# A change to a kernel

A Trainium2 kernel in Tile for eight cores. Each change is traced through the code before it is run; then its result is given, and at the end why.

## The inputs

From the reference program:

~~~python
D_MODEL = 1024
BATCH = 1
SEQ = 256
DEPTH = 2
HEAD_DIM = 64
HY_WIDTH = D_MODEL // 2
HY_ORDER = 2
HY_FILT_HIDDEN = 64
HY_POS_BANDS = 16
HY_EMB = 1 + 2 * HY_POS_BANDS
HY_FAST_DECAY_PCT = 0.3
HY_SLOW_DECAY_PCT = 1.5
HY_DECAY_TARGET = 1e-2
WINDOWS = (128, 512, 2048)
DILATIONS = (1, 4, 16)
N_GROUPS = 3
HEADS_PER_GROUP = 4
N_ATT_HEADS = N_GROUPS * HEADS_PER_GROUP
ATT_WIDTH = N_ATT_HEADS * HEAD_DIM
ATT_OUT = HEADS_PER_GROUP * HEAD_DIM
REL_BUCKETS = 32
REL_MAX_DISTANCE = 1024
D_FF = (8 * D_MODEL // 3) // 128 * 128
N_BRANCH = 2
IN_WIDTH = 3 * HY_WIDTH + 3 * ATT_WIDTH
EPS = 1e-6
NEG = -1e30
kernel_name = "hybrid_hyena_dilated_attn_macaron"
_first_inputs = setup_float32
_narrow_inputs = setup_float32
~~~

The reference program's inputs, by name, type and shape, before any split over the cores:

~~~text
x: bfloat16 [1, 256, 1024]
rel_bias: bfloat16 [32, 12]
ffn1_norm: bfloat16 [2, 1024]
ffn1_w_gate: bfloat16 [2, 1024, 2688]
ffn1_w_up: bfloat16 [2, 1024, 2688]
ffn1_w_down: bfloat16 [2, 2688, 1024]
mix_norm: bfloat16 [2, 1024]
w_in: bfloat16 [2, 1024, 3840]
w_gate: bfloat16 [2, 1024, 2048]
b_gate: bfloat16 [2, 2048]
hy_conv_w: bfloat16 [2, 3, 1536]
hy_conv_b: bfloat16 [2, 1536]
hy_filt_w1: bfloat16 [2, 33, 64]
hy_filt_b1: bfloat16 [2, 64]
hy_filt_w2: bfloat16 [2, 64, 64]
hy_filt_b2: bfloat16 [2, 64]
hy_filt_w3: bfloat16 [2, 64, 2048]
hy_skip: bfloat16 [2, 2, 512]
q_norm: bfloat16 [2, 64]
k_norm: bfloat16 [2, 64]
w_hy_proj: bfloat16 [2, 512, 1024]
w_at_proj: bfloat16 [2, 256, 1024]
w_out: bfloat16 [2, 1024, 1024]
ffn2_norm: bfloat16 [2, 1024]
ffn2_w_gate: bfloat16 [2, 1024, 2688]
ffn2_w_up: bfloat16 [2, 1024, 2688]
ffn2_w_down: bfloat16 [2, 2688, 1024]
~~~

## The kernel

This version passes the check below. Parts that the changes do not touch are left out, as marked.

~~~python
import math
import numpy as np
import concourse.bass as bass
from concourse import mybir
A3 = ("core_a", "core_b", "hbm")
BF = mybir.dt.bfloat16
F16 = mybir.dt.float16
F32 = mybir.dt.float32
AF = mybir.ActivationFunctionType
OP = mybir.AluOpType
AX = mybir.AxisListType
EPS = 1e-6
NEG = -1e30
ASC = 2.0 ** -6
GSC = 2.0 ** -5
def input_shard_spec():
    return {
        "ffn1_w_gate": (None, None, A3), "ffn1_w_up": (None, None, A3), "ffn1_w_down": (None, A3, None),
        "ffn2_w_gate": (None, None, A3), "ffn2_w_up": (None, None, A3), "ffn2_w_down": (None, A3, None),
        "w_hy_proj": (None, None, A3), "w_at_proj": (None, None, A3), "w_out": (None, None, A3),
    }
def _perm():
    return np.concatenate([np.arange(0, 256, 2), np.arange(1, 256, 2)])
def _bucket(rel):
    rel = np.asarray(rel)
    n = np.abs(rel)
    nf = np.maximum(n, 1).astype(np.float32)
    large = 8 + (np.log(nf / np.float32(8)) / np.float32(math.log(128.0)) * np.float32(8)).astype(np.int32)
    large = np.minimum(large, 15)
    return np.where(rel > 0, 16, 0) + np.where(n < 8, n, large)
def _constants():
# ... lines 32 to 45 left out
    fwd = fw.reshape(2, 128, 4, 128).transpose(1, 0, 2, 3)
# ... lines 47 to 57 left out
    eye = np.eye(128, dtype=np.float32)
# ... lines 59 to 67 left out
    return dict(msk=msk.astype(np.float16), zT=zT, dec=np.ascontiguousarray(dec2.astype(np.float16)),
                fwd=np.ascontiguousarray(fwd.astype(np.float16)), inv=np.ascontiguousarray(inv.astype(np.float16)),
                oh=np.ascontiguousarray(oh.reshape(33, 1280)).astype(np.float16),
                eye=np.ascontiguousarray(np.stack([eye, up, dn], 1)).astype(np.float16))
def kernel(tc, ins, outs):
    nc = tc.nc
    out = outs[0]
    pid = nc.partition_id()
    par = pid % 2
    omp = (pid + 1) % 2
    hd = pid // 2
    cst = {k: nc.inline_tensor(v, name="cst_" + k) for k, v in _constants().items()}
    V, S, G, T, SY = nc.vector, nc.scalar, nc.gpsimd, nc.tensor, nc.sync
    with tc.sbuf_pool(name="pers", bufs=1) as P, tc.sbuf_pool(name="work", bufs=2) as W, \
            tc.psum_pool(name="ps", bufs=8) as PSP, tc.tile_pool(name="dr", bufs=1, space=bass.MemoryType.DRAM) as DR:
        su_cm = tc.sbuf_pool(name="setup", bufs=1)
        SU = su_cm.__enter__()
        def ps(shape, dt=F32):
            return PSP.tile(shape, dt, name="ps", tag="ps")
        loads = []
        def load(out, in_, lag=3):
            ins_ = SY.dma_start(out=out, in_=in_)
            if len(loads) >= lag and len(loads) > 12:
                tc.add_manual_dep(ins_.ins, loads[-lag].name,
                                  mybir.DependencyInfo(mybir.DependencyClass.Sync, mybir.DependencyReason.DATA), reason="pace")
            loads.append(ins_.ins)
        S.preload_act_table_set("silu_and_others")
        nhalf = P.tile([128, 1], F32, name="nhalf")
        V.memset(nhalf[:], -0.5)
        def RSQ(o, i):
            G.tensor_tensor(o, i, nhalf[:].to_broadcast(list(i.shape)), OP.pow)
        xt = SU.tile([128, 2, 1024], BF, name="xt")
        xo = SU.tile([128, 2, 128], BF, name="xo")
        xsrc = ins["x"][0].rearrange("(i b) f -> i b f", b=2)
        for b in range(2):
            SY.dma_start(out=xt[:, b], in_=xsrc[:, b])
        eyes = P.tile([128, 3, 128], F16, name="eyes")
        SY.dma_start(out=eyes[:], in_=cst["eye"][:])
        eye, sup, sdn = eyes[:, 0, :], eyes[:, 1, :], eyes[:, 2, :]
        rows = SU.tile([64, 128], BF, name="rows")
        V.memset(rows[:], 0.0)
# ... lines 109 to 115 left out
        FW = {}
        for l in range(2):
            for n in ("ffn1", "ffn2"):
# ... lines 119 to 121 left out
                FW[n, l] = (P.tile([128, 8, 2, 336], BF, name=f"{n}gu{l}"), P.tile([128, 2, 1024], BF, name=f"{n}da{l}"),
                            P.tile([80, 1024], BF, name=f"{n}db{l}"))
        def load_gu(n, l, split):
            gu = FW[n, l][0]
            for j, w in enumerate(("gate", "up")):
                src = ins[f"{n}_w_{w}"][l].rearrange("(k p) f -> p k f", p=128)
                st = 8 // split
                for q in range(split):
                    load(gu[:, q * st:(q + 1) * st, j, :], src[:, q * st:(q + 1) * st])
        def load_d(n, l, split):
            gu, da, db = FW[n, l]
            d = ins[f"{n}_w_down"][l]
            if split == 1:
                load(da[:], d[0:256, :].rearrange("(j p) f -> p j f", p=128))
            else:
                for j in range(2):
                    load(da[:, j], d[j * 128:(j + 1) * 128, :])
            load(db[:], d[256:336, :])
        wi = [P.tile([128, 8, 768], BF, name=f"wi{l}") for l in range(2)]
        wgt = [P.tile([128, 8, 256], BF, name=f"wgt{l}") for l in range(2)]
        why = [P.tile([64, 8, 128], BF, name=f"why{l}") for l in range(2)]
        wat = [P.tile([64, 4, 128], BF, name=f"wat{l}") for l in range(2)]
        wo = [P.tile([128, 8, 128], BF, name=f"wo{l}") for l in range(2)]
        def load_wi(l, idx):
            src = ins["w_in"][l].rearrange("(k p) f -> p k f", p=128)
            cols = []
            for t in (0, 1, 2):
                cols.append((t * 512, pid * 64))
            for (t, g) in ((1, 0), (2, 0), (0, 0), (0, 1), (0, 2), (1, 1), (1, 2), (2, 1), (2, 2)):
                cols.append((1536 + t * 768 + g * 256, hd * 64))
            for i in idx:
                base, dyn = cols[i]
                load(wi[l][:, :, i * 64:(i + 1) * 64], src[:, :, base:base + 512 if i < 3 else base + 256][:, :, bass.ds(dyn, 64)])
        def load_wg(l):
            gsrc = ins["w_gate"][l].rearrange("(k p) f -> p k f", p=128)
            for t in range(2):
                for q in range(2):
                    load(wgt[l][:, q * 4:q * 4 + 4, t * 128:(t + 1) * 128],
                         gsrc[:, q * 4:q * 4 + 4, t * 1024:(t + 1) * 1024][:, :, bass.ds(pid * 128, 128)])
        def load_wp(l):
            load(wat[l][:], ins["w_at_proj"][l].rearrange("(c p) f -> p c f", p=64))
            load(why[l][:], ins["w_hy_proj"][l].rearrange("(c p) f -> p c f", p=64))
            src = ins["w_out"][l].rearrange("(k p) f -> p k f", p=128)
            for q in range(2):
                load(wo[l][:, q * 4:q * 4 + 4], src[:, q * 4:q * 4 + 4])
# ... lines 167 to 175 left out
        msk = SU.tile([64, 6], F16, name="msk")
        SY.dma_start(out=msk[:], in_=cst["msk"][:, :, bass.ds(pid, 1)].rearrange("p j o -> p (j o)"))
        load(FW["ffn1", 0][0][:, :, 1, :], ins["ffn1_w_up"][0].rearrange("(k p) f -> p k f", p=128))
        zT = SU.tile([33, 256], F32, name="zT")
        load(zT[:], cst["zT"][:])
        w1b = SU.tile([33, 2, 64], BF, name="w1b")
        load(w1b[:], ins["hy_filt_w1"].rearrange("l k h -> k l h"), 6)
        w2b = SU.tile([128, 64], BF, name="w2b")
        load(w2b[:], ins["hy_filt_w2"].rearrange("l k h -> (l k) h"), 6)
        fb = SU.tile([128, 2], BF, name="fb")
# ... lines 186 to 188 left out
        oh = SU.tile([33, 1280], F16, name="oh")
        load(oh[:], cst["oh"][:], 6)
        tab = SU.tile([33, 3], BF, name="tab")
        V.memset(tab[32:33, :], NEG)
        load(tab[0:32, :], ins["rel_bias"].rearrange("r (g h) -> r g h", h=4)[:, :, bass.ds(hd, 1)], 6)
        w3b = SU.tile([128, 4, 64], BF, name="w3b")
        load(w3b[:], ins["hy_filt_w3"].rearrange("l k (q c) -> (l k) q c", q=4)[:, :, bass.ds(pid * 64, 64)], 6)
        dec = SU.tile([128, 4, 64], F16, name="dec")
        load(dec[:], cst["dec"].rearrange("p b d c -> p (b d) c")[:, :, bass.ds(pid * 64, 64)], 6)
        crow = SU.tile([1, 22, 64], BF, name="crow")
        cbrow = P.tile([1, 6, 64], BF, name="cbrow")
        load(crow[:, 0:18, :], ins["hy_conv_w"].rearrange("l a (t c) -> (l a t) c", t=3).unsqueeze(0)[:, :, bass.ds(pid * 64, 64)], 6)
        load(crow[:, 18:22, :], ins["hy_skip"].rearrange("l o c -> (l o) c").unsqueeze(0)[:, :, bass.ds(pid * 64, 64)], 6)
        load(cbrow[:], ins["hy_conv_b"].rearrange("l (t c) -> (l t) c", t=3).unsqueeze(0)[:, :, bass.ds(pid * 64, 64)], 6)
        load_wi(0, (3, 4, 0, 1, 2, 5, 6, 7, 8, 9, 10, 11))
        fwd = P.tile([128, 2, 4, 128], F16, name="fwd")
        load(fwd[:], cst["fwd"][:])
        inv = P.tile([128, 4, 256], F16, name="inv")
        load(inv[:], cst["inv"][:])
        load_wg(0)
        load_wp(0)
# ... lines 210 to 213 left out
        load_wi(1, (3, 4, 0, 1, 2, 5, 6, 7, 8, 9, 10, 11))
        load_wg(1)
        load_wp(1)
        ones = P.tile([128, 128], BF, name="ones")
        V.memset(ones[:], 1.0)
        onesd = P.tile([128, 1], BF, name="onesd")
        V.memset(onesd[:], 1.0 / 1024)
        eyeb = P.tile([128, 128], BF, name="eyeb")
        V.tensor_copy(eyeb[:], eye)
        pw = ps([128, 512])
        for n in range(11):
            T.matmul(pw[:], eyeb[:], xt[:, 0, 0:512], start=True, stop=True)
        hT = SU.tile([128, 2, 8, 128], F16, name="hT")
        h0s = []
        yg = P.tile([128, 2, 8, 128], F16, name="yg")
        for b in range(2):
            ss = SU.tile([128, 1], F32, name="ss0", bufs=2)
            S.activation(yg[:, b].bitcast(BF).rearrange("p r f -> p (r f)"), xt[:, b, :], AF.Square, accum_out=ss[:])
            V.tensor_scalar(ss[:], ss[:], 1.0 / 1024, EPS, OP.mult, OP.add)
            RSQ(ss[:], ss[:])
            h0 = SU.tile([128, 1024], F16, name="h0", bufs=2)
            V.tensor_scalar_mul(h0[:], xt[:, b, :], ss[:])
            h0s.append(h0)
        pcol = ps([128, 64], BF)
        T.transpose(pcol[:], rows[:], eyeb[0:64, 0:64])
        colv = P.tile([128, 64], F32, name="colv")
        V.tensor_copy(colv[:], pcol[:])
        g0 = colv[:, rowix["ffn1_norm", 0]:rowix["ffn1_norm", 0] + 8]
        for b in range(2):
            pt = ps([128, 8, 128], F16)
            for k in range(8):
                T.transpose(pt[:, k, :], h0s[b][:, k * 128:(k + 1) * 128], eye)
            V.tensor_tensor(hT[:, b, 0:6], pt[:, 0:6], g0[:, 0:6].unsqueeze(2).to_broadcast([128, 6, 128]), OP.mult)
            for k in (6, 7):
                S.activation(hT[:, b, k], pt[:, k], AF.Copy, scale=g0[:, k:k + 1])
        RS = 0.5 / ASC
        NS = 42
        xg = {i: P.tile([128, 2, 8, 128], F16, name=f"xg{i}") for i in range(1, 4)}
        xg[4], xg[5] = xg[1], xg[2]
        ssg = {i: P.tile([128, 2, 8], F32, name=f"ssg{i}") for i in range(1, 6)}
        a2 = {}
        for i in range(4):
            a2[i] = P.tile([128, 2, 8, 128], F16, name=f"a2{i}") if i < 2 else a2[i - 2]
        hyr = P.tile([64, 8, 256], F16, name="hyr")
        atr = P.tile([64, 8, 128], F16, name="atr")
        og = xg[3][:].bitcast(BF)
        shared = [t[:] for t in [xg[1], xg[2], xg[3]] + list(ssg.values()) + [a2[0], a2[1], hyr, atr, yg]]
        cc_cm = tc.collective(replica_groups=[list(range(8))], shared_outs=shared, sems=NS)
        cc = cc_cm.__enter__()
        nsem = [0]
        def bcast(dst, src, acq, **kw):
            s = cc.sems[nsem[0]]
            nsem[0] += 1
            inc = cc.remote_dma_broadcast_einops(dst, src, remote_sem=s, **kw)
            cc.wait_inc(s, inc, acquire=[acq])
        bgh = P.tile([128, 4], F32, name="bgh")
        gqk = P.tile([128, 2, 2], F32, name="gqk")
        gcur = P.tile([128, 5, 3], F32, name="gcur")
        xres = P.tile([128, 256], F32, name="xres")
        xrg = P.tile([128, 256], F32, name="xrg")
        def setup_cols():
            i0 = rowix["bg", 0]
            V.tensor_scalar_mul(bgh[:], colv[:, i0:i0 + 4], 0.5)
            for t, n in enumerate(("q_norm", "k_norm")):
                V.tensor_scalar_mul(gqk[:, :, t], colv[:, rowix[n]:rowix[n] + 2], 0.125 if t == 0 else 1.0)
            pown = ps([128, 6])
            sel = SU.tile([64, 128], BF, name="sel")
            V.tensor_copy(sel[:], rows[:])
            T.matmul(pown[:], sel[:], msk[:], start=True, stop=True)
            for q, sc in enumerate((GSC, GSC * RS, GSC * 0.5)):
                V.tensor_scalar_mul(gcur[:, :, q], pown[:, 0:5], sc)
            for b in range(2):
# ... lines 286 to 289 left out
        def send_x(i, b, pr, scale, q, wm=0):
            bs = slice(b * 128, (b + 1) * 128)
            x16 = W.tile([128, 128], F16, name="x16")
            V.scalar_tensor_tensor(x16[:], pr[:], gcur[:, i - 1, q:q + 1], xrg[:, bs], OP.mult, OP.add)
            bcast(xg[i][:, b], x16[:], xg[i][:, b], repeat="R p f -> S p R f")
            if wm:
                warm(x16[:], wm)
            V.scalar_tensor_tensor(xres[:, bs], pr[:], scale, xres[:, bs], OP.mult, OP.add)
            sq = W.tile([128, 128], BF, name="sq")
            S.activation(sq[:], xres[:, bs], AF.Square)
            pm = ps([128, 1])
            T.matmul(pm[:], sq[:], onesd[:], start=True, stop=True)
            sc = W.tile([128, 1], F32, name="sc")
            V.tensor_copy(sc[:], pm[:])
            bcast(ssg[i][:, b], sc[:], ssg[i][:, b], repeat="R p f -> S p (R f)")
            if i < 5:
                S.activation(xrg[:, bs], xres[:, bs], AF.Copy, scale=gcur[:, i, 0:1])
        def reduce_x(fi, b, i):
            pr = ps([128, 128])
            for R in range(8):
                T.matmul(pr[:], eye, a2[fi][:, b, R, :], start=(R == 0), stop=(R == 7))
            send_x(i, b, pr, RS, 1)
        def bcast_row(col, dst, mul):
            dgn = W.tile([128, 128], F16, name="dgn")
            V.tensor_scalar(dgn[:], eye, col, mul, OP.mult, OP.mult)
            pb = ps([128, 128])
            T.matmul(pb[:], ones[:], dgn[:], start=True, stop=True)
            V.tensor_copy(dst, pb[:])
        def norm_col(i, b):
            ms = W.tile([128, 1], F32, name="ms")
            V.reduce_sum(ms[:], ssg[i][:, b], AX.X)
            V.tensor_scalar(ms[:], ms[:], EPS, None, OP.add)
            RSQ(ms[:], ms[:])
            return ms
        BL = ((0, 128), (128, 128), (256, 80))
        class FF:
            def __init__(self, n, l, b, fi, rhs, norm=None):
                self.w = FW[n, l]
                self.b, self.fi, self.rhs, self.norm = b, fi, rhs, norm
                self.pg = {}
                self.rb = None
                self.act = W.tile([128, 3, 128], F16, name="act")
            def gu(self, j, qs=(0, 1)):
                o, m = BL[j]
                if j not in self.pg:
                    self.pg[j] = ps([128, 2, 128])
                pg = self.pg[j]
                for q in qs:
                    for k in range(8):
                        T.matmul(pg[0:m, q, :], self.w[0][:, k, q, o:o + m], self.rhs[:, k, :], start=(k == 0), stop=(k == 7))
            def col(self):
                self.ms = norm_col(*self.norm)
            def bc(self):
                self.rb = W.tile([128, 128], F32, name="rb")
                bcast_row(self.ms[:], self.rb[:], 1.0 / GSC)
            def acts(self, j):
                o, m = BL[j]
                pg, rb, act = self.pg[j], self.rb, self.act
                s = W.tile([128, 128], F16, name="s")
                if rb is None:
                    S.activation(s[0:m], pg[0:m, 0, :], AF.Silu)
                    V.scalar_tensor_tensor(act[0:m, j, :], pg[0:m, 1, :], ASC, s[0:m], OP.mult, OP.mult)
                else:
                    gr = W.tile([128, 128], F16, name="gr")
                    ur = W.tile([128, 128], F16, name="ur")
                    V.tensor_tensor(gr[0:m], pg[0:m, 0, :], rb[0:m], OP.mult)
                    S.activation(s[0:m], gr[0:m], AF.Silu)
                    V.scalar_tensor_tensor(ur[0:m], pg[0:m, 1, :], ASC, rb[0:m], OP.mult, OP.mult)
                    V.tensor_tensor(act[0:m, j, :], s[0:m], ur[0:m], OP.mult)
            def down(self):
                _, da, db = self.w
                act = self.act
                part = W.tile([128, 8, 128], F16, name="part")
                for hf in range(2):
                    pd = ps([128, 4, 128])
                    for o in range(4):
                        c = (hf * 4 + o) * 128
                        for j in range(2):
                            T.matmul(pd[:, o, :], da[:, j, c:c + 128], act[:, j, :], start=(j == 0), stop=False)
                        T.matmul(pd[:, o, :], db[:, c:c + 128], act[0:80, 2, :], start=False, stop=True)
                    if hf == 0:
                        S.activation(part[:, 0:4, :], pd[:], AF.Copy)
                    else:
                        V.tensor_copy(part[:, 4:8, :], pd[:])
                bcast(a2[self.fi][:, self.b], part[:], a2[self.fi][:, self.b], rearrange="R p S f -> S p R f")
        def table(name):
            tc.keep_in_program_order(S.preload_act_table_set(name))
        def warm(stat, n):
            pw = ps([128, 512])
            for _ in range(n):
                T.matmul(pw[0:stat.shape[1], :], stat, fwd[0:stat.shape[0], 0].rearrange("p a f -> p (a f)"), start=True, stop=True)
        cvw = [P.tile([128, 3, 192], F16, name=f"cw{l}") for l in range(2)]
        gt = P.tile([128, 2, 4, 256], F16, name="gt")
        bt = P.tile([128, 512], BF, name="bt")
        def filters():
            w1f = SU.tile([33, 2, 64], F32, name="w1f")
            V.tensor_copy(w1f[:], w1b[:])
            w2f = SU.tile([128, 64], F32, name="w2f")
            V.tensor_copy(w2f[:], w2b[:])
            fbf = SU.tile([128, 2], F32, name="fbf")
            V.tensor_copy(fbf[:], fb[:])
            MAG = 12582912.0
            def sin_of(pm, bias, dst):
                a = SU.tile([128, 256], F32, name="sa")
                nn = SU.tile([128, 256], F32, name="sn")
                V.tensor_scalar(a[:], pm[:], bias, None, OP.add)
                V.tensor_scalar(nn[:], a[:], 1.0 / (2 * math.pi), MAG, OP.mult, OP.add)
                V.tensor_scalar(nn[:], nn[:], MAG, -2 * math.pi, OP.subtract, OP.mult)
                V.tensor_tensor(a[:], a[:], nn[:], OP.add)
                V.tensor_scalar(a[:], a[:], 3.14159, -3.14159, OP.min, OP.max)
                S.activation(dst, a[:], AF.Sin)
# ... lines 401 to 403 left out
            h1 = SU.tile([128, 256], F32, name="h1")
# ... lines 405 to 410 left out
            h2 = SU.tile([128, 256], F16, name="h2")
            sin_of(pm2, fbf[:, 1:2], h2[:])
            yield
            kd = SU.tile([128, 2, 2, 2, 2, 64], F16, name="kd")
# ... lines 415 to 421 left out
            sqk = SU.tile([128, 2, 2, 2, 2, 64], BF, name="sqk")
# ... lines 423 to 425 left out
            for hf in range(2):
                n = 0
                for tb in range(2):
                    for d in range(2):
                        T.matmul(pss[:, hf:hf + 1], sqk[:, tb, d, hf].rearrange("p o c -> p (o c)"), ones[:, 0:1], start=(n == 0), stop=(n == 3))
                        n += 1
            rsc = SU.tile([128, 2], F32, name="rsc")
            V.tensor_scalar(rsc[:], pss[:], EPS, None, OP.add)
            RSQ(rsc[:], rsc[:])
            pmn = SU.tile([128, 2, 2, 256], F16, name="pmn")
            kf = kd[:].rearrange("p t d l o c -> p t d (l o c)")
            V.tensor_tensor(pmn[:, 0], kf[:, :, 0, :], kf[:, :, 1, :], OP.add)
            V.tensor_tensor(pmn[:, 1], kf[:, :, 0, :], kf[:, :, 1, :], OP.subtract)
            rs = SU.tile([128, 256], F32, name="rs")
            for hf in range(2):
                bcast_row(rsc[:, hf:hf + 1], rs[:, hf * 128:(hf + 1) * 128], 1.0 / 256)
            skb = SU.tile([128, 256], F32, name="skb")
            for n0, n1 in ((0, 512), (512, 1024), (1024, 1408)):
                pb = ps([128, 512])
                T.matmul(pb[:, 0:n1 - n0], ones[0:1, :], crow[:].rearrange("p a c -> p (a c)")[:, n0:n1], start=True, stop=True)
                for l in range(2):
                    a, e = max(n0, l * 576), min(n1, l * 576 + 576)
                    if a < e:
                        S.activation(cvw[l][:].rearrange("p a c -> p (a c)")[:, a - l * 576:e - l * 576], pb[:, a - n0:e - n0], AF.Copy)
                if n1 == 1408:
                    V.tensor_scalar_mul(skb[:], pb[:, 1152 - n0:1408 - n0], 1.0 / 256)
            yield
            for fbk in range(4):
                pf = ps([128, 256])
                ri = fbk // 2
                for tb in range(2):
                    T.matmul(pf[:], fwd[:, tb, fbk, :], pmn[:, ri, tb, :], start=(tb == 0), stop=(tb == 1))
                if ri == 0:
                    V.tensor_tensor(gt[:, 0, fbk, :], pf[:], rs[:], OP.mult)
                    V.tensor_tensor(gt[:, 0, fbk, :], gt[:, 0, fbk, :], skb[:], OP.add)
                    S.activation(gt[:, 0, fbk + 2, :], gt[:, 0, fbk, :], AF.Copy)
                else:
                    V.tensor_tensor(gt[:, 1, fbk - 2, :], pf[:], rs[:], OP.mult)
                    S.activation(gt[:, 1, fbk, :], gt[:, 1, fbk - 2, :], AF.Copy, scale=-1.0)
            yield
        def bias_table():
            trep = SU.tile([128, 1280], BF, name="trep")
            for n, (n0, n1, g) in enumerate(((0, 512, 0), (512, 768, 0), (768, 1024, 1), (1024, 1280, 2))):
                pb = ps([128, 512])
                T.matmul(pb[:, 0:n1 - n0], tab[:, g:g + 1].to_broadcast([33, 128]), oh[:, n0:n1], start=True, stop=True)
                if n % 2:
                    V.tensor_copy(trep[:, n0:n1], pb[:, 0:n1 - n0])
                else:
                    S.activation(trep[:, n0:n1], pb[:, 0:n1 - n0], AF.Copy)
            scr = DR.tile([128 * 1280], BF, name="scr")
            S.dma_start(out=scr[:].rearrange("(p f) -> p f", p=128), in_=trep[:])
            return scr
        def bias_load(scr):
            fl = scr[0:128 * 1279].rearrange("(i w) -> i w", w=1279)
            S.dma_start(out=bt[:, 0:256].rearrange("p (a w) -> p a w", a=2),
                        in_=fl[:, bass.ds(omp * 256 + 127, 512)].rearrange("p (a w) -> p a w", a=2)[:, :, 0:128])
            for c in (3, 4):
                S.dma_start(out=bt[:, (c - 1) * 128:c * 128], in_=fl[:, c * 256 + 127:c * 256 + 255])
        def mixer(l, i, MX, early):
            X = xg[i]
            wiw, wgw = wi[l], wgt[l]
            pkv = ps([128, 2, 128])
            phy = ps([128, 2, 192])
            def kvhy(b):
                for k in range(8):
                    T.matmul(pkv[:, b, :], X[:, b, k, :], wiw[:, k, 192:320], start=(k == 0), stop=(k == 7))
                for k in range(8):
                    T.matmul(phy[:, b, :], X[:, b, k, :], wiw[:, k, 0:192], start=(k == 0), stop=(k == 7))
            kvhy(0)
            early()
            xp = MX.tile([128, 8, 128], F16, name="xp", bufs=1)
            V.tensor_copy(xp[:], X[:, bass.ds(par, 1)].rearrange("p o k t -> p (o k) t"))
            kvhy(1)
            pow_ = ps([128, 448])
            for k in range(8):
                T.matmul(pow_[:], xp[:, k, :], wiw[:, k, 320:768], start=(k == 0), stop=(k == 7))
            mst = MX.tile([128, 2], F32, name="mst", bufs=1)
            V.reduce_sum(mst[:], ssg[i][:], AX.X)
            V.tensor_scalar(mst[:], mst[:], EPS, GSC * GSC, OP.add, OP.mult)
            rt = MX.tile([128, 2], F32, name="rt", bufs=1)
            S.activation(rt[:], mst[:], AF.Ln)
            S.activation(rt[:], rt[:], AF.Exp, scale=-0.5)
            mo = MX.tile([128, 2], F32, name="mo", bufs=1)
            V.tensor_copy(mo[:, 0:1], mst[:, bass.ds(par, 1)])
            V.tensor_copy(mo[:, 1:2], rt[:, bass.ds(par, 1)])
            eo = MX.tile([128, 3], F32, name="eo", bufs=1)
            V.tensor_scalar_mul(eo[:, 0:1], mo[:, 0:1], EPS)
            V.tensor_scalar_mul(eo[:, 1:3], mst[:], EPS)
            hp = MX.tile([128, 2, 192], F16, name="hp", bufs=1)
            for b in range(2):
                S.activation(hp[:, b, :], phy[:, b, :], AF.Copy, scale=rt[:, b:b + 1])
            qsq = MX.tile([128, 7, 64], F32, name="qsq", bufs=1)
            S.activation(qsq[:, 5:7, :], pkv[:, :, 0:64], AF.Square)
            S.activation(qsq[:, 0:5, :], pow_[:, 0:320].rearrange("p (h d) -> p h d", d=64), AF.Square)
            hw = MX.tile([128, 3, 2, 192], F16, name="hw", bufs=1)
            for tap in range(3):
                V.tensor_tensor(hw[:, tap], hp[:], cvw[l][:, tap:tap + 1, :].to_broadcast([128, 2, 192]), OP.mult)
            ssq = MX.tile([128, 7], F32, name="ssq", bufs=1)
            V.reduce_sum(ssq[:], qsq[:], AX.X)
            rq = MX.tile([128, 7], F32, name="rq", bufs=1)
            V.tensor_scalar(rq[:, 0:5], ssq[:, 0:5], 1.0 / 64, eo[:, 0:1], OP.mult, OP.add)
            V.scalar_tensor_tensor(rq[:, 5:7], ssq[:, 5:7], 1.0 / 64, eo[:, 1:3], OP.mult, OP.add)
            S.activation(rq[:], rq[:], AF.Ln)
            S.activation(rq[:], rq[:], AF.Exp, scale=-0.5)
            pgt = {}
            def gates(t):
                pg = ps([128, 2, 128])
                for b in range(2):
                    for k in range(8):
                        T.matmul(pg[:, b, :], wgw[:, k, t * 128:(t + 1) * 128], X[:, b, k, :], start=(k == 0), stop=(k == 7))
                pgt[t] = pg
            gates(1)
            pc = ps([128, 2, 192])
            for b in range(2):
                mats = [(eye, hw[:, 1, b]), (eye, hw[:, 2, 1] if b == 0 else hw[:, 0, 0]), (sup, hw[:, 0, 1]) if b == 0 else (sdn, hw[:, 2, 0])]
                T.matmul(pc[:, b, :], ones[0:1, :], cbrow[:, l * 3:l * 3 + 3].rearrange("p a c -> p (a c)"), start=True, stop=False)
                for n, (m, rr) in enumerate(mats):
                    T.matmul(pc[:, b, :], m, rr, start=False, stop=(n == 2))
            qk = MX.tile([128, 7, 64], F16, name="qk", bufs=1)
            V.tensor_tensor(qk[:, 5:7, :], pkv[:, :, 0:64], rq[:, 5:7].unsqueeze(2).to_broadcast([128, 2, 64]), OP.mult)
            V.tensor_tensor(qk[:, 0:5, :], pow_[:, 0:320].rearrange("p (h d) -> p h d", d=64), rq[:, 0:5].unsqueeze(2).to_broadcast([128, 5, 64]), OP.mult)
            pt = ps([64, 7, 128], F16)
            for j in (5, 6, 0, 1, 2, 3, 4):
                T.transpose(pt[:, j, :], qk[:, j, :], eye)
            hc = MX.tile([128, 2, 192], F16, name="hc", bufs=1)
            S.activation(hc[:], pc[:], AF.Copy)
            qt = MX.tile([64, 7, 128], F16, name="qt", bufs=1)
            V.tensor_scalar_mul(qt[:, 0:3, :], pt[:, 0:3, :], gqk[0:64, l, 0:1])
            S.activation(qt[:, 3:7, :], pt[:, 3:7, :], AF.Copy, scale=gqk[0:64, l, 1:2])
            psc = ps([128, 512])
            T.matmul(psc[:], eyeb[:], bt[:], start=True, stop=False, skip_group_check=True)
            z = hc[:, :, 0:64]
            def dft(z):
                pu = ps([128, 4, 64])
                for fbk in range(4):
                    for b in range(2):
                        T.matmul(pu[:, fbk, :], fwd[:, b, fbk, :], z[:, b, :], start=(b == 0), stop=(b == 1))
                return pu
            def mulf(pu, o):
                tt = MX.tile([128, 2, 4, 64], F16, name="tt", bufs=2)
                c0 = (l * 2 + o) * 64
                for n in range(2):
                    V.tensor_tensor(tt[:, n], pu[:], gt[:, n, :, c0:c0 + 64], OP.mult)
                return tt
            def idft(tt):
                pv = ps([128, 2, 64])
                for b in range(2):
                    bs = slice(b * 128, (b + 1) * 128)
                    n = 0
                    for tn in range(2):
                        for fbk in range(4):
                            fi = fbk if tn == 0 else (fbk + 2) % 4
                            T.matmul(pv[:, b, :], inv[:, fi, bs], tt[:, tn, fbk, :], start=(n == 0), stop=(n == 7))
                            n += 1
                return pv
            def gate(pv, o):
                zn = MX.tile([128, 2, 64], F16, name="zn", bufs=2)
                V.tensor_tensor(zn[:], pv[:], hc[:, :, 64 * (o + 1):64 * (o + 2)], OP.mult)
                return zn[:]
            pu = dft(z)
            T.matmul(psc[:, 0:256], qt[:, 0, :], qt[:, 5:7, :].rearrange("p a t -> p (a t)"), start=False, stop=False, skip_group_check=True)
            T.matmul(psc[:, 256:384], qt[:, 1, :], qt[:, 3, :], start=False, stop=False, skip_group_check=True)
            T.matmul(psc[:, 384:512], qt[:, 2, :], qt[:, 4, :], start=False, stop=True, skip_group_check=True)
            gates(0)
            vv = MX.tile([128, 4, 64], F16, name="vv", bufs=1)
            S.activation(vv[:, 2:4, :], pow_[:, 320:448].rearrange("p (h d) -> p h d", d=64), AF.Copy, scale=mo[:, 1:2])
            nm = MX.tile([128, 1], F32, name="nm", bufs=1)
            V.tensor_reduce(nm[:], psc[:], AX.X, OP.max, negate=True)
            pr = MX.tile([128, 512], F16, name="pr", bufs=1)
            den = MX.tile([128, 1], F32, name="den", bufs=1)
            S.activation(pr[:], psc[:], AF.Exp, bias=nm[:], accum_out=den[:])
            tt = mulf(pu, 0)
            V.reciprocal(den[:], den[:])
            dg = MX.tile([128, 128], F16, name="dg", bufs=1)
            V.tensor_scalar_mul(dg[:], eye, den[:])
            table("silu_and_others")
            for b in range(2):
                S.activation(vv[:, b, :], pkv[:, b, 64:128], AF.Copy, scale=rt[:, b:b + 1])
            rbm = MX.tile([128, 256], F32, name="rbm", bufs=1)
            for b in range(2):
                dgn = W.tile([128, 128], F16, name="dgn")
                V.tensor_scalar_mul(dgn[:], eye, rt[:, b:b + 1])
                pb = ps([128, 128])
                T.matmul(pb[:], ones[:], dgn[:], start=True, stop=True)
                V.tensor_copy(rbm[:, b * 128:(b + 1) * 128], pb[:])
            pv = idft(tt)
            ppt = ps([128, 4, 128])
            for j in range(4):
                T.matmul(ppt[:, j, :], pr[:, j * 128:(j + 1) * 128], dg[:], start=True, stop=True)
            z = gate(pv, 0)
            prt = MX.tile([128, 4, 128], F16, name="prt", bufs=1)
            S.activation(prt[:], ppt[:], AF.Copy)
            pu = dft(z)
            tt = mulf(pu, 1)
# ... lines 620 to 622 left out
            ya = MX.tile([64, 128], F16, name="ya", bufs=1)
            S.activation(ya[:], pya[:], AF.Copy)
            bcast(atr[:], ya[:], atr[:], repeat="R p f -> S p R f")
            pv = idft(tt)
            z = gate(pv, 1)
# ... lines 628 to 630 left out
            zt = MX.tile([64, 256], F16, name="zt", bufs=1)
# ... lines 632 to 634 left out
            tg = MX.tile([128, 2, 256], F32, name="tg", bufs=1)
# ... lines 636 to 641 left out
            yb = MX.tile([128, 256], F32, name="yb", bufs=1)
            V.scalar_tensor_tensor(yb[:], tg[:, 1, :], 1.0, pat[:], OP.add, OP.mult)
            y16 = MX.tile([128, 256], F16, name="y16", bufs=1)
            for b in range(2):
# ... lines 646 to 649 left out
                ya2 = MX.tile([128, 128], F32, name="ya2", bufs=2)
# ... lines 651 to 654 left out
            for b in range(2):
                px = ps([128, 128])
                for k in range(8):
                    T.matmul(px[:], wo[l][:, k, :], yg[:, b, k, :], start=(k == 0), stop=(k == 7))
                send_x(i + 1, b, px, 0.5, 2, 7 if b else 0)
        setup_cols()
        flt = filters()
        F = [FF("ffn1", 0, b, 0, hT[:, b]) for b in range(2)]
        for b in range(2):
            for j in range(3):
                F[b].gu(j, (0,))
        next(flt)
        for j in range(3):
            F[0].gu(j, (1,))
            F[0].acts(j)
        next(flt)
        for j in range(3):
            F[1].gu(j, (1,))
            F[1].acts(j)
        F[0].down()
        F[1].down()
        scr = bias_table()
        reduce_x(0, 0, 1)
        next(flt)
        mx_cm = tc.sbuf_pool(name="mixp", bufs=1)
        MX = mx_cm.__enter__()
        table("natural_log_exp_and_others")
        def early0():
            reduce_x(0, 1, 1)
            bias_load(scr)
            next(flt)
            next(flt)
        mixer(0, 1, MX, early0)
        load_gu("ffn2", 1, 2)
        load_d("ffn2", 1, 2)
        F = [FF("ffn2", 0, b, 1, xg[2][:, b], (2, b)) for b in range(2)]
        H = [FF("ffn1", 1, b, 2, xg[3][:, b], (3, b)) for b in range(2)]
        def first(f):
            f.gu(0)
            f.col()
            f.gu(1)
            f.bc()
            f.acts(0)
            f.acts(1)
            f.gu(2)
            f.acts(2)
# ... lines 701 to 729 left out
        H[1].acts(2)
        reduce_x(2, 0, 4)
        H[1].down()
        table("natural_log_exp_and_others")
        mixer(1, 4, MX, lambda: reduce_x(2, 1, 4))
        F = [FF("ffn2", 1, b, 3, xg[5][:, b], (5, b)) for b in range(2)]
        first(F[0])
        F[1].gu(0)
# ... lines 738 to 745 left out
        eyr = P.tile([128, 128], F16, name="eyr")
        V.tensor_scalar_mul(eyr[:], eye, 1.0 / RS)
        osrc = out[0].rearrange("(i b) f -> i b f", b=2)
        def final(b):
            xl = W.tile([128, 128], F16, name="xl")
            V.tensor_copy(xl[:], xres[:, b * 128:(b + 1) * 128])
            po = ps([128, 128])
            T.matmul(po[:], xl[:], eyr[:], start=True, stop=False)
            for R in range(8):
                T.matmul(po[:], a2[3][:, b, R, :], eye, start=False, stop=(R == 7))
            ob = W.tile([128, 128], BF, name="ob")
            S.activation(ob[:], po[:], AF.Copy, scale=RS)
            bcast(og[:, b], ob[:], og[:, b], repeat="R p f -> S p R f")
# ... lines 759 to 767 left out
~~~

## The check

Each version is built for the chip and then run in the instruction-level simulator with its race detector on. The run must end, and the outputs must be finite and agree with the reference within bounds. A version can fail by a data race, a semaphore race, a deadlock, NaN or inf, wrong values, a read of memory that it has not written, or a refusal by the build. The simulator fills memory that was never written with NaN and refuses most reads of bytes that still belong to an earlier tile. Tile gives a tile its slot at its first write; tiles of one tag take their slots in the order in which the code first writes them, while other ready work may be reordered; a deadlock over slots is found when the kernel is built. The race detector takes semaphore waits and drains, with what follows from them, as order. Queue order serves between TensorE's matmuls and transposes, except in the row-tile case below; on another engine it does not order a compute instruction's write after an earlier compute instruction's read, whatever the distance. It also counts as data races, when nothing orders them, two engines on one PSUM bank and 32-partition quadrant, reads included; two matmuls from different row tiles of one tiling mode into one bank and quadrant; and two Pool instructions in which different Q7 cores both read or both write the same 16 partitions, the cores being counted from each operand's start partition. A wait on an engine's compute instruction covers its earlier compute instructions. Most reads of SBUF or PSUM bytes last written under another tensor's name are refused, padding included.

## Change 1, to the kernel above

~~~diff
--- before.py
+++ after.py
@@ -85,15 +85,22 @@
         def ps(shape, dt=F32):
             return PSP.tile(shape, dt, name="ps", tag="ps")
         loads = []
-        def load(out, in_, lag=3):
+        def load(out, in_, lag=4):
             ins_ = SY.dma_start(out=out, in_=in_)
             if len(loads) >= lag and len(loads) > 12:
                 tc.add_manual_dep(ins_.ins, loads[-lag].name,
                                   mybir.DependencyInfo(mybir.DependencyClass.Sync, mybir.DependencyReason.DATA), reason="pace")
             loads.append(ins_.ins)
+        def pin(i):
+            return tc.keep_in_program_order(i)
         S.preload_act_table_set("silu_and_others")
         nhalf = P.tile([128, 1], F32, name="nhalf")
-        V.memset(nhalf[:], -0.5)
+        pin(V.memset(nhalf[:], -0.5))
+        ones = P.tile([128, 512], BF, name="ones")
+        V.memset(ones[:], 1.0)
+        pw = ps([128, 512])
+        for n in range(11):
+            T.matmul(pw[:], ones[:, 0:128], ones[:], start=True, stop=True)
         def RSQ(o, i):
             G.tensor_tensor(o, i, nhalf[:].to_broadcast(list(i.shape)), OP.pow)
         xt = SU.tile([128, 2, 1024], BF, name="xt")
@@ -214,21 +221,36 @@
         load_wi(1, (3, 4, 0, 1, 2, 5, 6, 7, 8, 9, 10, 11))
         load_wg(1)
         load_wp(1)
-        ones = P.tile([128, 128], BF, name="ones")
-        V.memset(ones[:], 1.0)
         onesd = P.tile([128, 1], BF, name="onesd")
         V.memset(onesd[:], 1.0 / 1024)
         eyeb = P.tile([128, 128], BF, name="eyeb")
         V.tensor_copy(eyeb[:], eye)
-        pw = ps([128, 512])
-        for n in range(11):
-            T.matmul(pw[:], eyeb[:], xt[:, 0, 0:512], start=True, stop=True)
+        RS = 0.5 / ASC
+        NS = 42
+        xg = {i: P.tile([128, 2, 8, 128], F16, name=f"xg{i}") for i in range(1, 4)}
+        xg[4], xg[5] = xg[1], xg[2]
+        ssg = {i: P.tile([128, 2, 8], F32, name=f"ssg{i}") for i in range(1, 6)}
+        a2 = {}
+        for i in range(4):
+            a2[i] = P.tile([128, 2, 8, 128], F16, name=f"a2{i}") if i < 2 else a2[i - 2]
+        hyr = P.tile([64, 8, 256], F16, name="hyr")
+        atr = P.tile([64, 8, 128], F16, name="atr")
+        yg = P.tile([128, 2, 8, 128], F16, name="yg")
+        og = xg[3][:].bitcast(BF)
+        shared = [t[:] for t in [xg[1], xg[2], xg[3]] + list(ssg.values()) + [a2[0], a2[1], hyr, atr, yg]]
+        cc_cm = tc.collective(replica_groups=[list(range(8))], shared_outs=shared, sems=NS)
+        cc = cc_cm.__enter__()
+        nsem = [0]
+        def bcast(dst, src, acq, **kw):
+            s = cc.sems[nsem[0]]
+            nsem[0] += 1
+            inc = cc.remote_dma_broadcast_einops(dst, src, remote_sem=s, **kw)
+            cc.wait_inc(s, inc, acquire=[acq])
         hT = SU.tile([128, 2, 8, 128], F16, name="hT")
         h0s = []
-        yg = P.tile([128, 2, 8, 128], F16, name="yg")
         for b in range(2):
             ss = SU.tile([128, 1], F32, name="ss0", bufs=2)
-            S.activation(yg[:, b].bitcast(BF).rearrange("p r f -> p (r f)"), xt[:, b, :], AF.Square, accum_out=ss[:])
+            S.activation(wi[1][:, b * 2:b * 2 + 2, 0:512], xt[:, b, :].rearrange("p (a f) -> p a f", a=2), AF.Square, accum_out=ss[:])
             V.tensor_scalar(ss[:], ss[:], 1.0 / 1024, EPS, OP.mult, OP.add)
             RSQ(ss[:], ss[:])
             h0 = SU.tile([128, 1024], F16, name="h0", bufs=2)
@@ -246,26 +268,6 @@
             V.tensor_tensor(hT[:, b, 0:6], pt[:, 0:6], g0[:, 0:6].unsqueeze(2).to_broadcast([128, 6, 128]), OP.mult)
             for k in (6, 7):
                 S.activation(hT[:, b, k], pt[:, k], AF.Copy, scale=g0[:, k:k + 1])
-        RS = 0.5 / ASC
-        NS = 42
-        xg = {i: P.tile([128, 2, 8, 128], F16, name=f"xg{i}") for i in range(1, 4)}
-        xg[4], xg[5] = xg[1], xg[2]
-        ssg = {i: P.tile([128, 2, 8], F32, name=f"ssg{i}") for i in range(1, 6)}
-        a2 = {}
-        for i in range(4):
-            a2[i] = P.tile([128, 2, 8, 128], F16, name=f"a2{i}") if i < 2 else a2[i - 2]
-        hyr = P.tile([64, 8, 256], F16, name="hyr")
-        atr = P.tile([64, 8, 128], F16, name="atr")
-        og = xg[3][:].bitcast(BF)
-        shared = [t[:] for t in [xg[1], xg[2], xg[3]] + list(ssg.values()) + [a2[0], a2[1], hyr, atr, yg]]
-        cc_cm = tc.collective(replica_groups=[list(range(8))], shared_outs=shared, sems=NS)
-        cc = cc_cm.__enter__()
-        nsem = [0]
-        def bcast(dst, src, acq, **kw):
-            s = cc.sems[nsem[0]]
-            nsem[0] += 1
-            inc = cc.remote_dma_broadcast_einops(dst, src, remote_sem=s, **kw)
-            cc.wait_inc(s, inc, acquire=[acq])
         bgh = P.tile([128, 4], F32, name="bgh")
         gqk = P.tile([128, 2, 2], F32, name="gqk")
         gcur = P.tile([128, 5, 3], F32, name="gcur")
@@ -304,16 +306,16 @@
             bcast(ssg[i][:, b], sc[:], ssg[i][:, b], repeat="R p f -> S p (R f)")
             if i < 5:
                 S.activation(xrg[:, bs], xres[:, bs], AF.Copy, scale=gcur[:, i, 0:1])
-        def reduce_x(fi, b, i):
+        def reduce_x(fi, b, i, wm=0):
             pr = ps([128, 128])
             for R in range(8):
                 T.matmul(pr[:], eye, a2[fi][:, b, R, :], start=(R == 0), stop=(R == 7))
-            send_x(i, b, pr, RS, 1)
+            send_x(i, b, pr, RS, 1, wm)
         def bcast_row(col, dst, mul):
             dgn = W.tile([128, 128], F16, name="dgn")
             V.tensor_scalar(dgn[:], eye, col, mul, OP.mult, OP.mult)
             pb = ps([128, 128])
-            T.matmul(pb[:], ones[:], dgn[:], start=True, stop=True)
+            T.matmul(pb[:], ones[:, 0:128], dgn[:], start=True, stop=True)
             V.tensor_copy(dst, pb[:])
         def norm_col(i, b):
             ms = W.tile([128, 1], F32, name="ms")
@@ -377,7 +379,7 @@
         def warm(stat, n):
             pw = ps([128, 512])
             for _ in range(n):
-                T.matmul(pw[0:stat.shape[1], :], stat, fwd[0:stat.shape[0], 0].rearrange("p a f -> p (a f)"), start=True, stop=True)
+                T.matmul(pw[0:stat.shape[1], :], stat, ones[0:stat.shape[0], :], start=True, stop=True)
         cvw = [P.tile([128, 3, 192], F16, name=f"cw{l}") for l in range(2)]
         gt = P.tile([128, 2, 4, 256], F16, name="gt")
         bt = P.tile([128, 512], BF, name="bt")
@@ -442,7 +444,7 @@
             skb = SU.tile([128, 256], F32, name="skb")
             for n0, n1 in ((0, 512), (512, 1024), (1024, 1408)):
                 pb = ps([128, 512])
-                T.matmul(pb[:, 0:n1 - n0], ones[0:1, :], crow[:].rearrange("p a c -> p (a c)")[:, n0:n1], start=True, stop=True)
+                T.matmul(pb[:, 0:n1 - n0], ones[0:1, 0:128], crow[:].rearrange("p a c -> p (a c)")[:, n0:n1], start=True, stop=True)
                 for l in range(2):
                     a, e = max(n0, l * 576), min(n1, l * 576 + 576)
                     if a < e:
@@ -477,10 +479,10 @@
             return scr
         def bias_load(scr):
             fl = scr[0:128 * 1279].rearrange("(i w) -> i w", w=1279)
-            S.dma_start(out=bt[:, 0:256].rearrange("p (a w) -> p a w", a=2),
-                        in_=fl[:, bass.ds(omp * 256 + 127, 512)].rearrange("p (a w) -> p a w", a=2)[:, :, 0:128])
+            pin(S.dma_start(out=bt[:, 0:256].rearrange("p (a w) -> p a w", a=2),
+                        in_=fl[:, bass.ds(omp * 256 + 127, 512)].rearrange("p (a w) -> p a w", a=2)[:, :, 0:128]))
             for c in (3, 4):
-                S.dma_start(out=bt[:, (c - 1) * 128:c * 128], in_=fl[:, c * 256 + 127:c * 256 + 255])
+                pin(S.dma_start(out=bt[:, (c - 1) * 128:c * 128], in_=fl[:, c * 256 + 127:c * 256 + 255]))
         def mixer(l, i, MX, early):
             X = xg[i]
             wiw, wgw = wi[l], wgt[l]
@@ -496,9 +498,6 @@
             xp = MX.tile([128, 8, 128], F16, name="xp", bufs=1)
             V.tensor_copy(xp[:], X[:, bass.ds(par, 1)].rearrange("p o k t -> p (o k) t"))
             kvhy(1)
-            pow_ = ps([128, 448])
-            for k in range(8):
-                T.matmul(pow_[:], xp[:, k, :], wiw[:, k, 320:768], start=(k == 0), stop=(k == 7))
             mst = MX.tile([128, 2], F32, name="mst", bufs=1)
             V.reduce_sum(mst[:], ssg[i][:], AX.X)
             V.tensor_scalar(mst[:], mst[:], EPS, GSC * GSC, OP.add, OP.mult)
@@ -511,22 +510,29 @@
             eo = MX.tile([128, 3], F32, name="eo", bufs=1)
             V.tensor_scalar_mul(eo[:, 0:1], mo[:, 0:1], EPS)
             V.tensor_scalar_mul(eo[:, 1:3], mst[:], EPS)
+            qsq = MX.tile([128, 7, 64], F32, name="qsq", bufs=1)
+            ssq = MX.tile([128, 7], F32, name="ssq", bufs=1)
+            rq = MX.tile([128, 7], F32, name="rq", bufs=1)
+            qk = MX.tile([128, 7, 64], F16, name="qk", bufs=1)
+            S.activation(qsq[:, 5:7, :], pkv[:, :, 0:64], AF.Square)
+            V.reduce_sum(ssq[:, 5:7], qsq[:, 5:7], AX.X)
+            V.scalar_tensor_tensor(rq[:, 5:7], ssq[:, 5:7], 1.0 / 64, eo[:, 1:3], OP.mult, OP.add)
+            pow_ = ps([128, 448])
+            for k in range(8):
+                T.matmul(pow_[:], xp[:, k, :], wiw[:, k, 320:768], start=(k == 0), stop=(k == 7))
+            S.activation(qsq[:, 0:5, :], pow_[:, 0:320].rearrange("p (h d) -> p h d", d=64), AF.Square)
+            V.reduce_sum(ssq[:, 0:5], qsq[:, 0:5], AX.X)
+            V.tensor_scalar(rq[:, 0:5], ssq[:, 0:5], 1.0 / 64, eo[:, 0:1], OP.mult, OP.add)
+            S.activation(rq[:], rq[:], AF.Ln)
+            S.activation(rq[:], rq[:], AF.Exp, scale=-0.5)
+            V.tensor_tensor(qk[:, 5:7, :], pkv[:, :, 0:64], rq[:, 5:7].unsqueeze(2).to_broadcast([128, 2, 64]), OP.mult)
+            V.tensor_tensor(qk[:, 0:5, :], pow_[:, 0:320].rearrange("p (h d) -> p h d", d=64), rq[:, 0:5].unsqueeze(2).to_broadcast([128, 5, 64]), OP.mult)
             hp = MX.tile([128, 2, 192], F16, name="hp", bufs=1)
             for b in range(2):
-                S.activation(hp[:, b, :], phy[:, b, :], AF.Copy, scale=rt[:, b:b + 1])
-            qsq = MX.tile([128, 7, 64], F32, name="qsq", bufs=1)
-            S.activation(qsq[:, 5:7, :], pkv[:, :, 0:64], AF.Square)
-            S.activation(qsq[:, 0:5, :], pow_[:, 0:320].rearrange("p (h d) -> p h d", d=64), AF.Square)
+                pin(S.activation(hp[:, b, :], phy[:, b, :], AF.Copy, scale=rt[:, b:b + 1]))
             hw = MX.tile([128, 3, 2, 192], F16, name="hw", bufs=1)
             for tap in range(3):
-                V.tensor_tensor(hw[:, tap], hp[:], cvw[l][:, tap:tap + 1, :].to_broadcast([128, 2, 192]), OP.mult)
-            ssq = MX.tile([128, 7], F32, name="ssq", bufs=1)
-            V.reduce_sum(ssq[:], qsq[:], AX.X)
-            rq = MX.tile([128, 7], F32, name="rq", bufs=1)
-            V.tensor_scalar(rq[:, 0:5], ssq[:, 0:5], 1.0 / 64, eo[:, 0:1], OP.mult, OP.add)
-            V.scalar_tensor_tensor(rq[:, 5:7], ssq[:, 5:7], 1.0 / 64, eo[:, 1:3], OP.mult, OP.add)
-            S.activation(rq[:], rq[:], AF.Ln)
-            S.activation(rq[:], rq[:], AF.Exp, scale=-0.5)
+                pin(V.tensor_tensor(hw[:, tap], hp[:], cvw[l][:, tap:tap + 1, :].to_broadcast([128, 2, 192]), OP.mult))
             pgt = {}
             def gates(t):
                 pg = ps([128, 2, 128])
@@ -535,18 +541,15 @@
                         T.matmul(pg[:, b, :], wgw[:, k, t * 128:(t + 1) * 128], X[:, b, k, :], start=(k == 0), stop=(k == 7))
                 pgt[t] = pg
             gates(1)
+            pt = ps([64, 7, 128], F16)
+            for j in (5, 6, 0, 1, 2, 3, 4):
+                T.transpose(pt[:, j, :], qk[:, j, :], eye)
             pc = ps([128, 2, 192])
             for b in range(2):
                 mats = [(eye, hw[:, 1, b]), (eye, hw[:, 2, 1] if b == 0 else hw[:, 0, 0]), (sup, hw[:, 0, 1]) if b == 0 else (sdn, hw[:, 2, 0])]
-                T.matmul(pc[:, b, :], ones[0:1, :], cbrow[:, l * 3:l * 3 + 3].rearrange("p a c -> p (a c)"), start=True, stop=False)
+                T.matmul(pc[:, b, :], ones[0:1, 0:128], cbrow[:, l * 3:l * 3 + 3].rearrange("p a c -> p (a c)"), start=True, stop=False)
                 for n, (m, rr) in enumerate(mats):
                     T.matmul(pc[:, b, :], m, rr, start=False, stop=(n == 2))
-            qk = MX.tile([128, 7, 64], F16, name="qk", bufs=1)
-            V.tensor_tensor(qk[:, 5:7, :], pkv[:, :, 0:64], rq[:, 5:7].unsqueeze(2).to_broadcast([128, 2, 64]), OP.mult)
-            V.tensor_tensor(qk[:, 0:5, :], pow_[:, 0:320].rearrange("p (h d) -> p h d", d=64), rq[:, 0:5].unsqueeze(2).to_broadcast([128, 5, 64]), OP.mult)
-            pt = ps([64, 7, 128], F16)
-            for j in (5, 6, 0, 1, 2, 3, 4):
-                T.transpose(pt[:, j, :], qk[:, j, :], eye)
             hc = MX.tile([128, 2, 192], F16, name="hc", bufs=1)
             S.activation(hc[:], pc[:], AF.Copy)
             qt = MX.tile([64, 7, 128], F16, name="qt", bufs=1)
@@ -590,23 +593,23 @@
             vv = MX.tile([128, 4, 64], F16, name="vv", bufs=1)
             S.activation(vv[:, 2:4, :], pow_[:, 320:448].rearrange("p (h d) -> p h d", d=64), AF.Copy, scale=mo[:, 1:2])
             nm = MX.tile([128, 1], F32, name="nm", bufs=1)
-            V.tensor_reduce(nm[:], psc[:], AX.X, OP.max, negate=True)
+            pin(V.tensor_reduce(nm[:], psc[:], AX.X, OP.max, negate=True))
             pr = MX.tile([128, 512], F16, name="pr", bufs=1)
             den = MX.tile([128, 1], F32, name="den", bufs=1)
             S.activation(pr[:], psc[:], AF.Exp, bias=nm[:], accum_out=den[:])
             tt = mulf(pu, 0)
-            V.reciprocal(den[:], den[:])
+            pin(V.reciprocal(den[:], den[:]))
             dg = MX.tile([128, 128], F16, name="dg", bufs=1)
-            V.tensor_scalar_mul(dg[:], eye, den[:])
+            pin(V.tensor_scalar_mul(dg[:], eye, den[:]))
             table("silu_and_others")
             for b in range(2):
                 S.activation(vv[:, b, :], pkv[:, b, 64:128], AF.Copy, scale=rt[:, b:b + 1])
             rbm = MX.tile([128, 256], F32, name="rbm", bufs=1)
             for b in range(2):
                 dgn = W.tile([128, 128], F16, name="dgn")
-                V.tensor_scalar_mul(dgn[:], eye, rt[:, b:b + 1])
+                pin(V.tensor_scalar_mul(dgn[:], eye, rt[:, b:b + 1]))
                 pb = ps([128, 128])
-                T.matmul(pb[:], ones[:], dgn[:], start=True, stop=True)
+                T.matmul(pb[:], ones[:, 0:128], dgn[:], start=True, stop=True)
                 V.tensor_copy(rbm[:, b * 128:(b + 1) * 128], pb[:])
             pv = idft(tt)
             ppt = ps([128, 4, 128])
@@ -667,20 +670,20 @@
         for j in range(3):
             F[0].gu(j, (1,))
             F[0].acts(j)
-        next(flt)
         for j in range(3):
             F[1].gu(j, (1,))
             F[1].acts(j)
         F[0].down()
         F[1].down()
+        next(flt)
         scr = bias_table()
-        reduce_x(0, 0, 1)
+        reduce_x(0, 0, 1, 6)
         next(flt)
         mx_cm = tc.sbuf_pool(name="mixp", bufs=1)
         MX = mx_cm.__enter__()
         table("natural_log_exp_and_others")
         def early0():
-            reduce_x(0, 1, 1)
+            reduce_x(0, 1, 1, 6)
             bias_load(scr)
             next(flt)
             next(flt)
@@ -731,7 +734,7 @@
         reduce_x(2, 0, 4)
         H[1].down()
         table("natural_log_exp_and_others")
-        mixer(1, 4, MX, lambda: reduce_x(2, 1, 4))
+        mixer(1, 4, MX, lambda: reduce_x(2, 1, 4, 4))
         F = [FF("ffn2", 1, b, 3, xg[5][:, b], (5, b)) for b in range(2)]
         first(F[0])
         F[1].gu(0)
~~~

### Trace

1. Hunks in order.
   - `load`: lag 3 becomes 4; `pin` is added and the `nhalf` memset is pinned.
   - `ones` grows to [128, 512] and moves to the front; 11 warm-up matmuls use it, with one `ps` slot.
   - The old `ones` and the old warm-up go. `xg`, `ssg`, `a2`, `hyr`, `atr`, `yg` and the collective move up.
   - The discarded output of `AF.Square` goes to `wi[1][:, b * 2:b * 2 + 2, 0:512]` instead of `yg`.
   - `reduce_x` gains `wm`; `ones[:, 0:128]` or `ones[0:1, 0:128]` replaces `ones[:]` or `ones[0:1, :]`; `warm` streams `ones` instead of `fwd`.
   - The `bias_load` DMAs are pinned.
   - In `mixer`, `pow_`, `qsq`, `ssq`, `rq`, `qk`, `hp` and `hw` are reordered, `pt` is written before `pc`, and several V and S instructions are pinned.
   - One `next(flt)` moves behind the `down()` calls; `wm` is 6, 6 and 4.

2. `lag`: once `len(loads)` is above 12, a load that keeps the default lag depends on `loads[-4]`. Each edge points to an earlier load, so it closes no cycle, and the load's own completion is tracked as before.

3. `ones`: `V.memset(ones[:], 1.0)` covers all 512 columns before the 11 matmuls read `ones[:, 0:128]` and `ones[:]`. The output [128, 512] F32 is 2 KiB, exactly one bank. Growth is 384 bf16 elements, 768 bytes per partition. In `warm`, the F16 stationary `x16` meets a BF moving operand; `T.matmul(pb[:], ones[:], dgn[:])` already mixes BF with F16. The shape is [128, 512] against 128 stationary partitions. Legal and written.

4. Could an unsliced `ones[:]` remain as a stationary operand of 512 columns? The printed uses are `ones[:, 0:128]`, `ones[0:1, 0:128]` and `ones[:, 0:1]`, all at most 128 columns. Parts of `setup_cols`, `filters` and `mixer` are left out and are not guessed at.

5. Collective moved: `bcast` still takes `cc.sems[nsem[0]]` from 0 upwards, and no `bcast` call is added, so the count against `NS = 42` is unchanged. `yg` no longer receives a local scratch write inside the collective, which explains the new destination of the square.

6. The new destination: who else writes `wi[1]`? The context lines stand just above the moved block:
   `load_wi(1, (3, 4, 0, 1, 2, 5, 6, 7, 8, 9, 10, 11))`.
   Each of the 12 DMAs writes `wi[1][:, :, i * 64:(i + 1) * 64]`, all eight k and together columns 0 to 767. The square comes later in the code:
   `S.activation(wi[1][:, b * 2:b * 2 + 2, 0:512], ...)`.
   For b = 0 it writes k = 0, 1; for b = 1 it writes k = 2, 3; columns 0 to 511 both times. The shapes [128, 2, 512] agree with the rearranged `xt`.

7. Is the order of the two writes open? Tile tracks write after write on the tile in code order, so each activation waits for the weight DMAs and then overwrites them. There is no race and no deadlock: the loads depend only on earlier loads. The question is whether a later load restores the bytes. The printed calls after `mixer(0, ...)` are `load_gu("ffn2", 1, 2)` and `load_d("ffn2", 1, 2)`, neither touching `wi`. Step 6 therefore stands: `wi[1][:, 0:4, 0:512]` holds squares of x when layer 1 starts.

8. The consumer: `mixer(1, 4, ...)` takes `wiw = wi[1]`. `phy` reads columns 0:192 and `pkv` 192:320 over k = 0..7, half of them corrupted; `pow_` reads 320:768, of which 320:512 is corrupted for k = 0..3. Layer 1's projections are wrong on every schedule.

9. Finite or not? The input draws are not printed; take x of unit variance and norm gains near 1. A squared entry then has second moment 3, so 512 corrupted rows give a projection of standard deviation about sqrt(512 · 3) = 39 after `rt`. In Hyena, `hp` passes a three-tap convolution into `hc`; with taps that keep the variance it stays near 39. The filter is scaled by `rsc` to unit energy, so the first `zn` is about 39 · 39 = 1500, and the second `gate` gives about 39 cubed, 59,000. `zn` is F16, with a largest finite value of 65504. Even with `hc` at 15, a threefold product of 3.5 sigma gives about 145,000. Overflow to inf is thus likely, and the later projection sums inf of both signs into NaN. With a much smaller x the values would stay finite and merely wrong.

10. Attention remains finite by itself: `rq` normalises q and k, and the maximum is subtracted before `Exp`. So the Hyena product is the place of overflow.

11. Mixer reorder: `qsq[:, 5:7]` is written before its `reduce_sum`; `rq[:, 5:7]` and `rq[:, 0:5]` are both written before `Ln`; `eo` and `mst` precede both. `pow_` is first written after `phy`; `pt` follows `qk`, while `pc` needs `hw`, which needs `phy` only. Each eight-slot `ps` predecessor has a reader that does not wait on a later slot: `pr`, `pw` and `pm` of `early` are free before `pow_`. No slot cycle shows.

12. `next(flt)` count: five before (two in the first loops' gaps, one after `reduce_x`, two in `early0`), five after. The moved segment still precedes the later ones, and `gt` is still produced before `mulf` reads it. The pinned `bias_load` DMAs read `scr`, written by a DMA issued in `bias_table`, which comes earlier.

13. Weighing: the overwrite of layer 1's loaded weights is certain and ends any chance of agreement. No build refusal, race or hang was found ahead of it. Between wrong finite values and overflow, the arithmetic of step 9 leans to inf and NaN through the F16 `zn`, with finite wrong values nearly as likely since the input scales are not printed. The forecast is failure with NaN or inf.

Verdict before the run: it produces NaN or inf (chance of passing: 3 in 100).

### Result

The version produced NaN or inf.

~~~text
concourse.bass_interp.WorkerFailure: Worker process crashed during simulation: 1 (exit code 1), 2 (exit code 1), 3 (exit code 1), 4 (exit code 1), 5 (exit code 1), 6 (exit code 1), 7 (exit code 1), 8 (exit code 1)
Worker 1 raised bass_rust.NonfiniteError: zn_1830 has 97 nonfinite elements, 1.18408203125%
(The other workers' errors are in this exception's `raised`, and on stderr.)
~~~

## Trying a fix

Steps 6 to 9 found this: squares over loaded `wi[1]`. `zn_1830` is the F16 product of `gate`; 97 is 1.184% of 8192, one half `z[:, b, :]`, fitting overflow tails. The square needs dead bytes; `h0`, wholly rewritten afterwards, costs no space and keeps `yg` free.

~~~diff
--- before.py
+++ after.py
@@ -251,8 +251,8 @@
         for b in range(2):
             ss = SU.tile([128, 1], F32, name="ss0", bufs=2)
-            S.activation(wi[1][:, b * 2:b * 2 + 2, 0:512], xt[:, b, :].rearrange("p (a f) -> p a f", a=2), AF.Square, accum_out=ss[:])
+            h0 = SU.tile([128, 1024], F16, name="h0", bufs=2)
+            S.activation(h0[:].bitcast(BF), xt[:, b, :], AF.Square, accum_out=ss[:])
             V.tensor_scalar(ss[:], ss[:], 1.0 / 1024, EPS, OP.mult, OP.add)
             RSQ(ss[:], ss[:])
-            h0 = SU.tile([128, 1024], F16, name="h0", bufs=2)
             V.tensor_scalar_mul(h0[:], xt[:, b, :], ss[:])
             h0s.append(h0)
~~~

`wi[1]` keeps its loaded weights, so layer 1 projects correctly. The squares go to `h0` as bf16, and `V.tensor_scalar_mul(h0[:], ...)` overwrites all 1024 columns after the chain through `ss`, before any transpose reads them. No tile or byte is added, and two slots serve two iterations. The square no longer waits for the weight loads, so the schedule shifts; a race hidden so far or a new slot deadlock is the remaining risk, and a modest one. Chance of passing: 85 in 100.

The patched version passed the check.

The pass confirms that the square's destination was the fault; the patch cures it, because the square now lands in bytes that `V.tensor_scalar_mul(h0[:], ...)` wholly rewrites. The patched version was not run on a chip. It keeps every other part of the change and adds no wait. None of those parts was tested alone.

## Why change 1 failed

The rule comes from the code: a discarded elementwise output needs a destination whose contents are dead at that moment and, if they are read at all, are fully written again before anything reads them. Before the change the square went to `yg`, ahead of `tc.collective` and not onto a loaded weight.

On a chip the same ordered overwrite would spoil layer 1's weights, so harm follows from the code; not run.

The trace in hindsight. Steps 6 and 7 decided it.

Step 11 is false twice. "`hw`, which needs `phy` only": `hp` also takes `scale=rt[:, b:b + 1]`, and `hw` multiplies by `cvw[l]`. "Each eight-slot `ps` predecessor has a reader": `pw` in `warm` is written by matmuls and read by nothing.

Step 4's list is wrong too: `ones[:, 0:1]` is a moving operand, and `ones[:]` and `ones[0:stat.shape[0], :]` are printed moving operands of 512 columns. The stationary uses printed are the two 128-column slices, so its conclusion stands. Step 5 says that `yg` "no longer" receives a scratch write inside the collective; in the first kernel that write stood before `tc.collective` was entered.

Step 9 assumed the scale of x and unit gains; its numbers recount correctly (39, 59,000, 145,000), and the message's `zn` supports the overflow it named. Step 7 relied on the left-out lines between `first` and `H[1].acts(2)` not reloading `wi[1]`. The patched version keeps the mixer reorder, `wm`, the moved collective and the moved `next(flt)`, which settles steps 5, 11 and 12 for the check. Since it changes only the square's destination and the place of the `h0` allocation, it also shows that no left-out line restored `wi[1]` in time.

To carry over. When an activation is kept only for its `accum_out` and its elementwise output is redirected to a borrowed tile, list every earlier write to that tile, DMA loads included, and every later read, and check that each byte it overwrites is written again before it is read, if it is read at all.
